# A change to a kernel

A Trainium2 kernel in Tile. Each change is traced through the code before it is run; then its result is given, and at the end why.

## The inputs

From the reference program:

~~~python
D_MODEL = 1024
BATCH = 1
SEQ = 512
DEPTH = 2
N_MIXERS = 2
N_A = (DEPTH + N_MIXERS - 1) // N_MIXERS
N_B = DEPTH // N_MIXERS
RWKV_HEAD = 64
RWKV_HEADS = D_MODEL // RWKV_HEAD
D_DECAY_LORA = max(32, int(round(1.8 * D_MODEL ** 0.5 / 32)) * 32)
D_AAA_LORA = max(32, int(round(1.8 * D_MODEL ** 0.5 / 32)) * 32)
D_MV_LORA = max(32, int(round(1.3 * D_MODEL ** 0.5 / 32)) * 32)
D_GATE_LORA = max(32, int(round(0.6 * D_MODEL ** 0.8 / 32)) * 32)
GN_EPS = RWKV_HEAD * 1e-5
ATT_HEADS = 16
ATT_HEAD_DIM = D_MODEL // ATT_HEADS
KV_LATENT = 128
IDX_HEADS = 8
IDX_DIM = 64
TOPK_MAX = 256
TOPK_DIV = 4
Q_BLOCK = 128
DSA_PROJ = ATT_HEADS * ATT_HEAD_DIM + KV_LATENT + IDX_HEADS * IDX_DIM + IDX_DIM + IDX_HEADS
REL_BUCKETS = 32
REL_MAX_DIST = 128
FFN_HIDDEN = -(-8 * D_MODEL // (3 * 256)) * 256
DEEPNORM_ALPHA = (2 * DEPTH) ** 0.25
DEEPNORM_BETA = (8 * DEPTH) ** -0.25
LN_EPS = 1e-5
DEPTH_2 = 1
HEAD_DIM = 64
N_HEADS_NSA = 8
N_KV_NSA = 2
N_HEADS_FOX = 8
def setup_inputs(seed=0):
    out = dict(first_inputs(seed))
    for name, value in second_inputs(seed + 1).items():
        if name != "x":
            out[name + "_2"] = value
    return out
def setup_inputs(seed=0):
    import zlib
    import numpy as np
    out = dict(_drawn_inputs(seed))
    spreads = {}
    factors = {'rwkv_w1': 8.0,
     'rwkv_w2': 8.0,
     'rwkv_a1': 4.354,
     'rwkv_a2': 4.32,
     'rwkv_k_k': 8.0,
     'rwkv_k_a': 6.0,
     'rwkv_lnx_g': 8.0,
     'rwkv_lnx_b': 5.192,
     'dsa_kv_norm': 6.871,
     'q_norm_nsa_2': 4.349,
     'k_norm_cmp_2': 7.334,
     'k_norm_slc_2': 7.906,
     'k_norm_win_2': 7.759,
     'cmp_pos_k_2': 8.0,
     'cmp_pos_v_2': 5.118,
     'q_norm_fox_2': 3.458,
     'k_norm_fox_2': 3.029,
     'ffn2_norm_2': 4.147,
     'ple_gate_norm_2': 26.316,
     'ple_norm_2': 10.834}
    for name, (base, spread) in spreads.items():
        noise = np.random.default_rng([zlib.crc32(name.encode()), seed]).standard_normal(out[name].shape)
        drawn = base * np.exp(spread * noise) if base else spread * noise
        out[name] = jnp.asarray(drawn.astype(out[name].dtype))
    for name, factor in factors.items():
        out[name] = (out[name] * factor).astype(out[name].dtype)
    return out
~~~

## The kernel

This version passes the check below. Parts that the changes do not touch are left out, as marked.

~~~python
from contextlib import ExitStack, contextmanager
from itertools import chain
import math
import numpy as np
import concourse.bass as bass
import concourse.tile as tile
from concourse import mybir
F32 = mybir.dt.float32
F32R = mybir.dt.float32r
BF = mybir.dt.bfloat16
AF = mybir.ActivationFunctionType
OP = mybir.AluOpType
AX = mybir.AxisListType
PSUM = bass.MemoryType.PSUM
DRAM = bass.MemoryType.DRAM
T = 512
D = 1024
NT = 4
KD = 8
FH = 2816
NH = FH // 128
EMH = math.exp(-0.5)
ALPHA = 4.0 ** 0.25
VECT = (["adab%d_%d" % (l, i) for l in range(2) for i in range(6)]
# ... lines 25 to 27 left out
ROWS = (["k_k", "k_a", "r_k", "lnx_g", "lnx_b"]
        + ["gt%d_%d" % (l, i) for l in range(2) for i in range(2)]
        + ["lng%d" % i for i in range(4)] + ["lnb%d" % i for i in range(4)] + ["plen"])
def host_consts():
    c = {}
    p = np.arange(128)
    c["ident"] = np.eye(128)
    c["cumu"] = np.where((p[:, None] // 64 == p[None, :] // 64) & (p[:, None] <= p[None, :]), -EMH, 0.0)
    s = p[:, None] % 64
    t = np.arange(64)[None, :]
    c["maska"] = np.concatenate([s < t] * 2 + [s <= t] * 2, 1)
    c["eye0"] = p[:, None] == t
    s = p[:, None] % 32
    t = np.arange(32)[None, :]
    for m in (1, 2, 4, 8, 16):
        c["lev%d" % m] = (s // (2 * m) == t // (2 * m)) & (s // m % 2 == 0) & (t // m % 2 == 1)
    c["eye32"] = s == t
    c["half"] = np.stack([p % 64 < 32, p % 64 >= 32], 1)
    t = np.arange(64)[None, :]
    s = p[:, None] % 64
    c["pair"] = (s == t) | (s == t // 32 * 32 + 31) & (t % 32 != 31)
    c["sel"] = np.broadcast_to(p[:, None] % 32 == 0, (128, 128))
    c["pcol"] = np.where(p[:, None] // 64 == np.arange(2)[None, :], -EMH, 0.0)
    c["mhalf"] = np.full((128, 8), -0.5)
    f = np.float32
    inv = f(500000.0) ** (-np.arange(0, 16, 2).astype(f) / f(16))
    ang = (np.arange(4)[None, :, None] * 128 + p[:, None, None]).astype(f) * inv
    cs, sn = np.cos(ang), np.sin(ang)
    c["cos"] = np.concatenate([cs, cs], 2).reshape(128, 64)
    c["sin"] = np.concatenate([-sn, sn], 2).reshape(128, 64)
    return c
def t5_onehot():
    f = np.float32
    n = 255 - np.arange(384)
    ok = (n >= 0) & (n < 128)
    nf = np.maximum(n, 1).astype(f)
    large = 16 + (np.log(nf / f(16)) / f(math.log(128 / 16)) * f(16)).astype(np.int32)
    b = np.where(n < 16, n, np.minimum(large, 31))
    k = np.arange(32)[:, None]
    return (((k == b) * 8.0 - (k == 31) * 8.0) * ok).astype(f)
_HC = host_consts()
CONST_OFF = {}
_o = 0
for _k, _v in _HC.items():
    CONST_OFF[_k] = (_o, _v.shape[1])
    _o += _v.shape[1]
CONST_W = _o
def pipe(gens, gap, filler=None, steps=1):
    gens = list(gens)
    live = []
    n = due = 0
    while gens or live:
        if gens and (n % gap == 0 or not live):
            live.append(gens.pop(0))
            n = 0
        n += 1
        for g in list(live):
            try:
                next(g)
            except StopIteration:
                live.remove(g)
        if filler is not None:
            due += steps
            while due >= 1:
                next(filler, None)
                due -= 1
    for _ in filler or ():
        pass
GAP = 10
STEPS = 1.6
NU = 4
MGAP = 2
MSTEPS = 1
CSTEPS = 1
FSTEPS = 2
LAG = 4
PTH = 4
PT = 3
EAT = 8
MNW = 4
PN = 8
PF = 3
AGAP = 4
TB = {"tmp": 12, "tc": 3, "ldR": 2, "ldK": 2, "ldV": 2, "ldG": 2, "th": 2, "uv": 3, "P": 6, "rn": 2, "bs": 2, "mn": 2,
      "vr": 2, "BK": 4, "bv": 5, "T1": 4, "FB": 1, "Nf": 3, "N": 2, "lev": 2, "Xt": 2, "X": 2, "Z": 3, "XF": 2}
CROWS = ("k_k", "k_a", "r_k", "lnx_b", "lnx_g")
class Net:
    def __init__(self, ctx, tc, I, out, dbg=None):
        self.ctx, self.tc, self.nc, self.I, self.out = ctx, tc, tc.nc, I, out
        self.dbg = dbg or {}
        nc = self.nc
        self.cp = ctx.enter_context(tc.tile_pool(name="cp", bufs=1))
        self.zp = ctx.enter_context(tc.tile_pool(name="zp", bufs=1))
        self.zh = self.zp.tile([128, KD, T], F32R, name="zh")
        self.zl = self.zp.tile([128, KD, T], F32R, name="zl")
        self.gp = ctx.enter_context(tc.tile_pool(name="gp", bufs=1))
        self.xp = ctx.enter_context(tc.tile_pool(name="xp", bufs=1))
        self.x = self.xroom(F32)
        self.rp = ctx.enter_context(tc.tile_pool(name="rp", bufs=1))
        self.gates = {}
        self.fins, self.live = [], []
        self.bn = {}
        self.lp = None
        self.share = self.nsplit = 0
        self.dp = ctx.enter_context(tc.tile_pool(name="dp", bufs=1, space=DRAM))
        self.xsave = self.dp.tile([128, NT, D], F32, name="xsave")
    def xroom(self, dt):
        return self.xp.tile([128, NT, D], dt, tag="x", name="x")
    def tick(self):
        for q in (self.fins, self.live):
            for g in list(q):
                if next(g, self) is self:
                    q.remove(g)
    def settle(self, left=0):
        while len(self.fins) > left:
            for _ in self.fins.pop(0):
                pass
    def finish(self):
        while self.live:
            self.tick()
    def ps(self, shape=(128, 512), dt=F32, tag="ps"):
        return self.pp.tile(list(shape), dt, tag=tag, name=tag, bufs=self.pb[tag])
    @contextmanager
    def banks(self, name, **pb):
        self.pb = pb
        with self.tc.tile_pool(name=name, bufs=8, space=PSUM) as self.pp:
            yield
    def setup(self):
        nc, I = self.nc, self.I
        self.cT = self.cp.tile([128, KD], F32, name="cT")
        nc.sync.dma_start(self.cT, I["cT"])
        self.vect = self.cp.tile([128, len(VECT), KD], F32, name="vect")
        nc.sync.dma_start(self.vect, I["vect"])
        ct = self.cp.tile([128, CONST_W], F32, name="consts")
        nc.sync.dma_start(ct, I["consts"])
        self.c = {k: ct[:, o:o + w] for k, (o, w) in CONST_OFF.items()}
        self.modT = self.cp.tile([128, 2, 6, KD], F32, name="modT")
        self.condb = self.cp.tile([128, KD, 32], F32, name="condb")
        cond = self.cp.tile([128, KD], F32, name="cond")
        nc.scalar.activation(cond, self.cT, AF.Silu)
        nc.vector.tensor_copy(self.condb, cond[:, :, None].to_broadcast([128, KD, 32]))
    def vec(self, name):
        return self.vect[:, VECT.index(name), :]
    def raw(self, src):
        n, out = src.shape[-1], []
        for h in range(0, n, 1024):
            r = self.rp.tile([128, 1024], F32, tag="raw", name="raw", bufs=4)
            self.nc.sync.dma_start(r[:, :min(n - h, 1024)], src[:, h:min(n, h + 1024)])
            out.append(r)
        return out
    def wslot(self, src, into=None):
        nc = self.nc
        n = src.shape[-1]
        out = []
        for h, r in enumerate(self.raw(src)):
            e = min(1024, n - h * 1024)
            hi, lo = into[h] if into else self.piece()
            self.split(r[:, :e], hi[:, :e], lo[:, :e])
            out.append((hi, lo))
        return out
    def piece(self):
        return tuple(self.wh.tile([128, 1024], F32R, tag=n, name=n, bufs=self.nw) for n in ("whi", "wlo"))
    def split(self, r, hi, lo):
        nc = self.nc
        nc.scalar.copy(hi, r)
        self.nsplit += 1
        if self.share and self.nsplit % self.share == 0:
            nc.gpsimd.tensor_tensor(lo, r, hi, op=OP.subtract)
        else:
            nc.vector.tensor_sub(lo, r, hi)
    def mm3(self, out, wh, wl, xh, xl, first, last):
        mm = self.nc.tensor.matmul
        mm(out, wh, xh, start=first, stop=False)
        mm(out, wh, xl, start=False, stop=False)
        mm(out, wl, xh, start=False, stop=last)
    def row(self, pool, name, eng=None, **k):
        t = pool.tile([128, D], F32, name="row_" + name, **k)
        i = ROWS.index(name)
        (eng or self.nc.gpsimd).dma_start(t, self.I["rows"][i:i + 1, :].to_broadcast([128, D]))
        return t
    def ada_chunk(self, l, ch):
# ... lines 209 to 216 left out
        row = self.gp.tile([128, 512], F32, tag="adarow", name="adarow", bufs=2)
# ... lines 218 to 235 left out
    def gate(self, l, part):
        key = (l, part)
        if key not in self.gates:
            self.gates[key] = self.row(self.gp, "gt%d_%d" % (l, part // 5), tag="gate", bufs=2)
        return self.gates[key]
    def ada(self, *chunks):
        for l, ch in chunks:
            yield from self.ada_chunk(l, ch)
    def rkv_tile(self, pool, p, q, t, w, xh, xl):
        o = self.ps((128, 256), tag="fil" if "fil" in self.pb else "ps")
        for k in range(KD):
            ws = slice((k % 4) * 256, (k % 4) * 256 + 256)
            wh, wl = w[k // 4]
            self.mm3(o, xh[:, k], xl[:, k], wh[:, ws], wl[:, ws], k == 0, k == KD - 1)
            if k % 2:
                yield
        f = pool.tile([128, 256], F32, tag="rkvo", name="rkvo", bufs=2)
        self.nc.scalar.copy(f, o)
        self.nc.sync.dma_start(self.rkv[p, q, t], f)
    def rwkv_proj(self):
        nc, tc, I = self.nc, self.tc, self.I
        self.rkv = self.dp.tile([3, 4, NT, 128, 256], F32, name="rkv")
        self.sag = self.dp.tile([3, NT, 128, 4, 256], F32, name="sag")
        self.xsd = self.dp.tile([2, 128, KD, 256], F32R, name="xsd")
        with ExitStack() as s:
            self.wh = s.enter_context(tc.tile_pool(name="wh0", bufs=1))
            self.nw, self.share = 4, 3
            pa = s.enter_context(tc.tile_pool(name="rwa", bufs=1))
            hinT = pa.tile([128, KD, T + 1], F32, name="hinT")
            xxT = pa.tile([128, KD, T], F32, name="xxT")
# ... lines 266 to 280 left out
            def modulate(ks, hf):
                for k in ks:
                    h = hinT[:, k, 1 + 256 * hf:257 + 256 * hf]
                    nc.scalar.activation(h, h, AF.Identity, scale=self.modT[:, 0, 1, k:k + 1],
                                         bias=self.modT[:, 0, 0, k:k + 1])
                    nc.vector.tensor_sub(xxT[:, k, half[hf]], hinT[:, k, 256 * hf:256 * hf + 256], h)
# ... lines 287 to 292 left out
            def mixed(p, hf, out=None):
# ... lines 294 to 298 left out
                for kq in range(2):
                    f = pa.tile([128, 4, 256], F32, name="xsf", bufs=2)
# ... lines 301 to 304 left out
                    if out == "dram":
                        hi, lo = (pa.tile([128, 4, 256], F32R, name=n, bufs=1) for n in ("xsh", "xsl"))
# ... lines 307 to 314 left out
            hwt = pa.tile([128, T], F32, name="hw")
            hw, hg2 = hwt[:65, :], hwt[96:, :]
            ha = pa.tile([65, T], F32, name="ha")
            hg = pa.tile([128, T], F32, name="hg")
            nc.gpsimd.memset(hwt, 1.0)
            nc.gpsimd.memset(ha, 1.0)
            w2t = pa.tile([128, D], F32, name="w2")
            w2, g2b = w2t[:65, :], w2t[96:, :]
            a2 = pa.tile([65, D], F32, name="a2")
            g2 = pa.tile([128, D], F32, name="g2")
# ... lines 325 to 340 left out
            for hf in range(2):
# ... lines 342 to 353 left out
                for t in (2 * hf, 2 * hf + 1):
                    tk = slice(t * 128, (t + 1) * 128)
                    for i, prods in enumerate((((hw, w2),), ((ha, a2),), ((hg, g2), (hg2, g2b)))):
                        for n in range(2):
# ... lines 358 to 361 left out
                            f = pa.tile([128, 512], F32, name="sago", bufs=2)
                            nc.scalar.activation(f, o, AF.Sigmoid if i < 2 else AF.Copy)
                            nc.sync.dma_start(self.sag[i, t, :, 2 * n:2 * n + 2], f.rearrange("p (q j) -> p q j", q=2))
            def tiles(p, q, hf, w, xs):
                for t in range(2):
                    tk = slice(t * 128, (t + 1) * 128)
                    for _ in self.rkv_tile(pa, p, q, 2 * hf + t, w, xs[0][:, :, tk], xs[1][:, :, tk]):
                        pass
# ... lines 370 to 389 left out
        nc, I = self.nc, self.I
# ... lines 391 to 412 left out
    def ple_proj(self, pool, w):
        nc, I = self.nc, self.I
        self.pes = self.dp.tile([4, NT, 128, 256], F32, name="pes")
        self.pss = self.cp.tile([128, NT, 4], F32, name="pss")
        self.wslot(I["ple_wp"], w)
        yield
        for t in range(NT):
            if t % 2 == 0:
                p, = self.raw(I["pT"])
                p = p.rearrange("p (k t) -> p k t", k=2)[:, :, t * 128:t * 128 + 256]
                ph, pl = (pool.tile([128, 2, 256], F32R, name=n, bufs=1) for n in ("ph", "pl"))
# ... lines 424 to 426 left out
            for q in range(4):
# ... lines 428 to 432 left out
                f = pool.tile([128, 256], F32, tag="rkvo", name="pe", bufs=2)
# ... lines 434 to 436 left out
    def rwkv(self):
        nc, tc, I = self.nc, self.tc, self.I
        with ExitStack() as s:
            pe = s.enter_context(tc.tile_pool(name="rwe", bufs=1))
            rows = [pe.tile([128, D], F32, name=n) for n in CROWS]
            with self.banks("pp1", ps=6, acc=2):
                self.rwkv_proj()
            with self.banks("pp2", ps=5, acc=2, fil=1):
                self.rwkv_core(s, s.enter_context(tc.tile_pool(name="rwc", bufs=1)), rows)
    def rwkv_core(self, s, pl, rows):
        nc, tc, I, c = self.nc, self.tc, self.I, self.c
        mm = nc.tensor.matmul
        kkb, kab, rkb, lbb, lgb = rows
        u = s.enter_context(tc.tile_pool(name="rwu", bufs=4))
        W = 256
        def tmp(n="tmp"):
            return u.tile([128, W], F32, tag=n, name=n, bufs=TB[n])
        def hv(t):
            return t.rearrange("p (h j) -> p h j", h=4)
        def bc(ap, n=64):
            return ap[:, :, None].to_broadcast([ap.shape[0], ap.shape[1], n])
        h2 = (slice(0, 64), slice(64, 128))
        quads = [slice(32 * g, 32 * g + 32) for g in range(4)]
        SV = [pl.tile([128, 2, 4, 64], F32, name="SV%d" % i) for i in range(4)]
        U0 = [[pl.tile([128, 4, 64], F32, name="U0_%d%d" % (i, k)) for k in range(2)] for i in range(2)]
        T2 = [pl.tile([128, 4, 2, 64], F32, name="T2_%d" % i) for i in range(NU)]
# ... lines 463 to 472 left out
        def ut(shape, name, tag=None):
            return u.tile(list(shape), F32, tag=tag or name, name=name, bufs=TB[tag or name])
        def unit(tt, hq):
# ... lines 476 to 485 left out
            R, K, V = [ut([128, W], n) for n in ("ldR", "ldK", "ldV")]
# ... lines 487 to 511 left out
            P = ut([64, 4, 2], "P")
# ... lines 513 to 538 left out
            BK = ut([128, 2, W], "BK")
# ... lines 540 to 553 left out
            FB = ut([64, 4, 2, 128], "FB")
# ... lines 555 to 589 left out
            N = ut([128, 4, 32], "N")
# ... lines 591 to 593 left out
            def blk(name):
                return ut([128, 4, 32], name)
            def level(m):
                n = blk("lev")
                nc.gpsimd.tensor_tensor(n, N, c["lev%d" % m][:, None, :].to_broadcast([128, 4, 32]), op=OP.mult)
                return n
# ... lines 600 to 604 left out
            for m in (2, 4, 8, 16):
# ... lines 606 to 611 left out
                Z = blk("Z")
# ... lines 613 to 626 left out
            XF = ut([128, 4, 64], "XF")
# ... lines 628 to 680 left out
            G = ut([128, W], "ldG")
# ... lines 682 to 718 left out
    def weights(self, name, nw=6):
        self.nw = nw
        return self.tc.tile_pool(name=name, bufs=1)
    def rest(self, upto):
        nc, tc, I, ctx = self.nc, self.tc, self.I, self.ctx
        with self.weights("wh1") as self.wh, ExitStack() as st:
            with self.banks("pp3", ps=6, acc=2):
                with tc.tile_pool(name="ep0", bufs=1) as self.lp:
# ... lines 727 to 739 left out
            with self.banks("pp5", ps=6, acc=2):
                with tc.tile_pool(name="ep1", bufs=1) as self.lp:
# ... lines 742 to 755 left out
        with self.banks("pp8", ps=6, acc=2), self.weights("wh3") as self.wh, tc.tile_pool(name="ep3", bufs=1) as self.lp:
# ... lines 757 to 759 left out
    def dump(self, name, upto, at):
        if upto == at and name in self.dbg:
            self.nc.sync.dma_start(self.dbg[name], self.x)
    def ln_fold(self, l, i):
        nc = self.nc
        part = (4, 3) if i == 0 else (1, 0)
        m = l if i == 0 else l + 1
        sc, sh = (self.modT[:, m, p, :] for p in part)
        A = self.xp.tile([128, KD], F32, tag="foldA", name="foldA", bufs=2)
        B = self.xp.tile([128, KD], F32, tag="foldB", name="foldB", bufs=2)
        n = 2 * l + i
        nc.vector.tensor_mul(A, self.vec("lng%d" % n), sc)
        nc.vector.tensor_mul(B, self.vec("lnb%d" % n), sc)
        nc.vector.tensor_add(B, B, sh)
        return A, B
# ... lines 775 to 793 left out
    def tz(self, name):
        if name == "zf":
            return self.gp.tile([128, 512], F32, tag="adarow", name=name, bufs=2)
        if self.lp is None:
            return self.gp.tile([128, D], F32, tag="gate", name=name, bufs=2)
        return self.lp.tile([128, D], F32, tag=name, name=name, bufs=2)
    def stats(self, t, h, y):
        if h == 0:
            self.bn[t] = self.lp.tile([128, 2, 6], F32, tag="bnst", name="bnst", bufs=5)
        self.nc.vector.bn_stats(self.bn[t][:, h, :], self.x[:, t, h * 512:(h + 1) * 512])
    def moments(self, t, eps):
        mv = self.lp.tile([128, 2], F32, tag="bnmv", name="bnmv", bufs=2)
        self.nc.vector.bn_aggr(mv, self.bn[t])
        rs = self.lp.tile([128, 2], F32, tag="bnrs", name="bnrs", bufs=2)
        self.nc.vector.tensor_scalar_add(rs[:, 0:1], mv[:, 1:2], eps)
        self.nc.gpsimd.tensor_tensor(rs[:, 0:1], rs[:, 0:1], self.c["mhalf"][:, 0:1], op=OP.pow)
        self.nc.vector.tensor_scalar_mul(rs[:, 1:2], mv[:, 0:1], -1.0)
        return rs
# ... lines 812 to 815 left out
        def half(t, h, y):
            s = slice(h * 512, (h + 1) * 512)
            nc.vector.tensor_mul(y, y, gt[:, s])
            x = self.x[:, t, s]
            nc.vector.scalar_tensor_tensor(x, x, ALPHA, y, op0=OP.mult, op1=OP.add)
        def fin(t):
            if not rows:
                rows.extend(self.row(self.lp, nm % n, tag="lnrow", bufs=2) for nm in ("lng%d", "lnb%d"))
            x = self.x[:, t, :]
            rs = self.moments(t, 1e-5)
            nc.vector.tensor_mul(rs[:, 1:2], rs[:, 1:2], rs[:, 0:1])
            nc.scalar.activation(x[:, :512], x[:, :512], AF.Identity, scale=rs[:, 0:1], bias=rs[:, 1:2])
            nc.vector.tensor_scalar(x[:, 512:], x[:, 512:], rs[:, 0:1], rs[:, 1:2], op0=OP.mult, op1=OP.add)
            yield
            self.to_zT(t, x, A, B)
            yield
        def affine():
            for t in range(NT):
                x = self.x[:, t, :]
                for h, eng in ((0, nc.vector), (1, nc.vector)):
                    s = slice(h * 512, (h + 1) * 512)
                    eng.tensor_tensor(x[:, s], x[:, s], rows[0][:, s], op=OP.mult)
                    eng.tensor_tensor(x[:, s], x[:, s], rows[1][:, s], op=OP.add)
                if i == 0:
                    nc.sync.dma_start(self.xsave[:, t, :], x)
# ... lines 841 to 862 left out
    def ffn(self, wgu, wd, ends, after=None):
# ... lines 864 to 890 left out
        def gate_up(js):
# ... lines 892 to 904 left out
            for j in js:
                pg, pu = ps[j]
                h = self.fp.tile([128, T], F32, tag="hid", name="hid", bufs=2)
# ... lines 908 to 910 left out
        def keep(j, h):
            hh = self.fp.tile([128, T], F32R, tag="hidh", name="hidh", bufs=5)
            hl = self.fp.tile([128, T], F32R, tag="hidl", name="hidl", bufs=5)
            nc.scalar.copy(hh, h)
            nc.vector.tensor_sub(hl, h, hh)
            hid[j] = (hh, hl)
        zs = [self.fp.tile([128, 4, 4, 256], F32R, name=n) for n in ("zsh", "zsl")]
# ... lines 918 to 935 left out
        def gate_up7(j, tail):
# ... lines 937 to 952 left out
            def prod(o, p, h, z, first):
                for k in range(4):
                    s = slice(h * 512 + k * 128, h * 512 + k * 128 + 128)
                    for i, (x, y) in enumerate(((p[0], z[0]), (p[0], z[1]), (p[1], z[0]))):
                        nc.tensor.matmul(o, x[:, s], y[k], start=first and k + i == 0, stop=k + i == 5,
                                         skip_group_check=not first)
            h, g = (self.fp.tile([128, 2, 256], F32, tag=n, name=n, bufs=2) for n in ("hid", "hid2"))
# ... lines 960 to 972 left out
            def rest():
                prod(u, p1, 0, zt(1), False)
                nc.scalar.copy(g[:, 1], u)
                yield
                prod(u, p3, 0, zt(2), False)
                nc.scalar.activation(h, h, AF.Silu)
                nc.vector.tensor_add(g[:, 1], g[:, 1], g[:, 0])
                nc.vector.tensor_mul(h[:, 0], h[:, 0], u)
                nc.vector.tensor_mul(h[:, 1], h[:, 1], g[:, 1])
                keep(j, h.rearrange("p i t -> p (i t)"))
# ... lines 983 to 986 left out
        for _ in sums():
# ... lines 988 to 996 left out
        for _ in tail:
            pass
        down(len(groups) - 1)
    def block_ffn(self, l, fin, after):
        nc = self.nc
        with self.tc.tile_pool(name="fp", bufs=1) as self.fp:
            gt = self.gate(l, 5)
            def first(t, h, y):
                if t == 0 and h == 0:
                    self.x = self.xroom(F32)
                nc.scalar.copy(self.x[:, t, h * 512:(h + 1) * 512], y)
            def mid(t, h, y):
                a = self.x[:, t, h * 512:(h + 1) * 512]
                nc.vector.tensor_add(a, a, y)
            def before(t):
                x = self.tz("zn")
                nc.sync.dma_start(x, self.xsave[:, t, :])
                for h in range(2):
                    s = slice(h * 512, (h + 1) * 512)
                    a = self.x[:, t, s]
                    nc.vector.tensor_mul(a, a, gt[:, s])
                    nc.vector.scalar_tensor_tensor(a, x[:, s], ALPHA, a, op0=OP.mult, op1=OP.add)
            def last(t, h, y):
                s = slice(h * 512, (h + 1) * 512)
                a = self.x[:, t, s]
                nc.vector.tensor_mul(y, y, gt[:, s])
                nc.vector.tensor_add(a, a, y)
            self.ffn(self.I["gu%d" % l], self.I["wd%d" % l], (first, mid, last, before, fin), after)
    def add_x(self, t, h, y, scale=1.0):
        x = self.x[:, t, h * 512:(h + 1) * 512]
        self.nc.vector.scalar_tensor_tensor(x, y, scale, x, op0=OP.mult, op1=OP.add)
    def half_ffn(self, i, fin):
        def end(t, h, y):
            self.add_x(t, h, y, 0.5)
        with self.tc.tile_pool(name="fp", bufs=1) as self.fp:
            self.ffn(self.I["gu2_%d" % i], self.I["wd2_%d" % i], (end, end, end, lambda t: None, fin))
    def rstd(self, ss, n, eps=1e-6):
        nc = self.nc
        nc.vector.tensor_scalar(ss, ss, 1.0 / n, eps, op0=OP.mult, op1=OP.add)
        nc.gpsimd.tensor_tensor(ss, ss, self.c["mhalf"][:, :1].to_broadcast([128, ss.shape[1]]), op=OP.pow)
    def rms(self, name):
        nc = self.nc
        sums = {}
        def part(t, h, room):
            if h == 0:
                sums[t] = self.xp.tile([128, 2], F32, tag="rmss", name="rmss", bufs=5)
            nc.scalar.activation(room, self.x[:, t, h * 512:(h + 1) * 512], AF.Square, accum_out=sums[t][:, h:h + 1])
        def fin(t):
            zn, ss = self.tz("zn"), sums[t]
            x, rs = self.x[:, t, :], ss[:, 0:1]
            nc.vector.tensor_add(rs, rs, ss[:, 1:2])
            self.rstd(rs, D)
            for h in range(2):
                s = slice(h * 512, (h + 1) * 512)
                nc.scalar.activation(zn[:, s], x[:, s], AF.Copy, scale=rs)
            yield
            yield
            self.to_zT(t, zn, self.vec(name))
# ... lines 1055 to 1060 left out
        def fin(t):
            if not rows:
                rows.extend(self.row(self.lp, nm, tag="lnrow", bufs=2) for nm in ("lng3", "lnb3"))
            rs = self.moments(t, 1e-5)
            room = self.tz("zn")
            for h in range(2):
                s = slice(h * 512, (h + 1) * 512)
                x = self.x[:, t, s]
                nc.vector.scalar_tensor_tensor(x, x, rs[:, 1:2], rows[0][:, s], op0=OP.add, op1=OP.mult)
                nc.vector.scalar_tensor_tensor(x, x, rs[:, 0:1], rows[1][:, s], op0=OP.mult, op1=OP.add)
                then.part(t, h, room[:, s])
            yield from then(t)
        fin.part = self.stats
        return fin
    def mixer(self):
        nc, tc, I, c = self.nc, self.tc, self.I, self.c
        with ExitStack() as st:
            m = st.enter_context(tc.tile_pool(name="mp", bufs=1))
            self.qa = m.tile([128, 8, T], F32R, name="qa")
            self.kn = [m.tile([128, 2, 2, T], F32R, name="kn%d" % b) for b in range(2)]
            self.vn = [m.tile([128, NT, 128], F32, name="vn%d" % b) for b in range(2)]
            self.qf, self.kf = (m.tile([128, 4, T], F32, name=n) for n in ("qf", "kf"))
            self.vf = m.tile([128, NT, 512], F32, name="vf")
            self.mp = m
            self.tok = [m.tile([128, 16, 2, 32], F32, tag="tok", name="tok", bufs=2) for b in range(2)]
            self.kc = m.tile([128, 2, 2, 32], F32R, name="kc")
            self.vc = m.tile([128, 2, 4, 64], F32, name="vc")
            nc.gpsimd.memset(self.vc, 0.0)
            self.ga = m.tile([128, NT, 24], F32, name="ga")
            self.lf = m.tile([128, NT, 2, 32], F32, name="lf")
            self.gain = m.tile([128, 6, 64], F32, name="gain")
            nc.gpsimd.dma_start(self.gain, I["hgain"][None].to_broadcast([128, 6, 64]))
            self.gcol = m.tile([128, 2], F32, name="gcol")
# ... lines 1094 to 1098 left out
            with self.weights("wh2", MNW) as self.wh, tc.tile_pool(name="mt", bufs=1) as self.mt:
                self.mix_proj(filler)
            self.mix_att(filler)
    def heads(self, x, y, n, gain=None):
        nc, mt = self.nc, self.mt
        hv = lambda a: a.rearrange("p (h j) -> p h j", h=n)
        sq = self.gp.tile([128, n * 64], F32, tag="adarow", name="hsq", bufs=2)
        ss = mt.tile([128, n], F32, tag="hss", name="hss", bufs=3)
        nc.scalar.activation(sq, x, AF.Square)
        nc.vector.reduce_sum(ss, hv(sq), axis=AX.X)
        self.rstd(ss, 64)
        nc.vector.tensor_mul(hv(y), hv(x), ss[:, :, None].to_broadcast([128, n, 64]))
        if gain is not None:
            nc.gpsimd.tensor_tensor(hv(y), hv(y), self.gain[:, gain:gain + 1, :].to_broadcast([128, n, 64]), op=OP.mult)
    def rope(self, y, n, t):
        nc, mt = self.nc, self.mt
        x = y.rearrange("p (h j) -> p h j", h=n)
        a, b = (mt.tile([128, n, 16], F32, tag="rp%d%d" % (n, i), name="rp", bufs=2) for i in range(2))
        cs, sn = (self.c[k][:, None, t * 16:t * 16 + 16] for k in ("cos", "sin"))
        g = (nc.vector if n == 2 else nc.gpsimd).tensor_tensor
        g(a, x[:, :, :16], cs.to_broadcast([128, n, 16]), op=OP.mult)
        g(b[:, :, :8], x[:, :, 8:16], sn[:, :, :8].to_broadcast([128, n, 8]), op=OP.mult)
        g(b[:, :, 8:], x[:, :, :8], sn[:, :, 8:].to_broadcast([128, n, 8]), op=OP.mult)
        g(x[:, :, :16], a, b, op=OP.add)
    def mix_proj(self, filler):
        nc, I, c, mt = self.nc, self.I, self.c, self.mt
# ... lines 1125 to 1137 left out
        def flip(src, n, tag="ps"):
            pt = self.ps((128, n, 128), tag=tag)
            for i in range(n):
                nc.tensor.transpose(pt[:, i, :], src[:, i * 128:(i + 1) * 128], c["ident"])
            return pt
        def keys(b, x, t, tk):
            k = mt.tile([128, 128], F32, name="kst", bufs=2)
            self.heads(x, k, 2, 2 + b)
            self.rope(k, 2, t)
            kd = mt.tile([128, 2, 2, 64], F32, name="kd", bufs=2)
            nc.vector.tensor_copy(kd, k.rearrange("p (g j) -> p g j", g=2)[:, :, None, :].to_broadcast([128, 2, 2, 64]))
            yield
            yield
            pt = flip(kd.rearrange("p g e j -> p (g e j)"), 2)
            nc.scalar.copy(self.kn[b][:, 0, :, tk], pt)
            nc.vector.tensor_sub(self.kn[b][:, 1, :, tk], pt, self.kn[b][:, 0, :, tk])
        toks = [self.ps(tag="acc") for _ in range(2)]
        def kv(t, o, tk):
            y = mt.tile([128, 256], F32, name="kvt", bufs=2)
# ... lines 1157 to 1173 left out
        def qn(t, o, tk):
            y = mt.tile([128, 512], F32, name="qt", bufs=3)
            self.heads(o, y, 8, 0)
            self.rope(y, 8, t)
            yield
            yield
            yield
            pt = flip(y, 4)
            for e in range(2):
                hs, ls = slice(64 * e, 64 * e + 64), slice(64 - 64 * e, 128 - 64 * e)
                nc.scalar.copy(self.qa[hs, e::2, tk], pt[hs])
                nc.vector.tensor_sub(self.qa[ls, e::2, tk], pt[hs], self.qa[hs, e::2, tk])
        def kw(t, o, tk):
# ... lines 1187 to 1195 left out
            a = mt.tile([128, NT, 8], F32, name="fa")
# ... lines 1197 to 1209 left out
    def fox_proj(self):
        nc, I, c = self.nc, self.I, self.c
# ... lines 1212 to 1214 left out
        def flip(y, dst, tk, i):
            pt = self.ps((128, 2, 128), tag="fil")
            for k in range(2):
                nc.tensor.transpose(pt[:, k, :], y[:, k * 128:(k + 1) * 128], c["ident"])
            nc.scalar.activation(dst[:, :, tk], pt, AF.Copy, scale=self.gcol[:, i:i + 1])
            yield
        sets = [(q, p) for q in range(2) for p in range(3)]
        def split(r, g):
            self.split(r[g], *ws[g])
# ... lines 1224 to 1228 left out
        for (q, p), after in zip(sets, sets[1:] + [None]):
            for t in range(NT):
# ... lines 1231 to 1247 left out
                else:
                    y = self.gp.tile([128, 256], F32, tag="gate", name="qt", bufs=2)
# ... lines 1250 to 1257 left out
        nc, I, c = self.nc, self.I, self.c
# ... lines 1259 to 1313 left out
    def mix_att(self, filler):
        nc, tc, I, c = self.nc, self.tc, self.I, self.c
        mm = nc.tensor.matmul
        with ExitStack() as st:
            w = st.enter_context(tc.tile_pool(name="ma", bufs=1))
            on, of = (w.tile([128, NT, T], F32, name=n) for n in ("on", "of"))
            idb = w.tile([128, 128], BF, name="idb2")
            nc.vector.tensor_copy(idb, c["ident"])
            mb = w.tile([128, 128], BF, name="mb")
# ... lines 1323 to 1325 left out
            mc = w.tile([128, NT, 32], F32, name="mcm")
# ... lines 1327 to 1329 left out
            cs = w.tile([128, T], F32R, name="cs")
            hs8 = w.tile([128, 8], F32R, name="hs8")
            def sums():
                tri = w.tile([128, T], F32, tag="pn", name="tri", bufs=PN)
# ... lines 1334 to 1344 left out
                cl = w.tile([128, T], F32R, tag="pn", name="cl", bufs=PN)
# ... lines 1346 to 1349 left out
            def soft(o, n, p, sm):
                mx = w.tile([128, 1], F32, tag="mx", name="mx", bufs=4)
                nc.vector.reduce_max(mx, o[:, :n], axis=AX.X)
                nc.vector.tensor_scalar_mul(mx, mx, -0.125)
                nc.scalar.activation(p[:, :n], o[:, :n], AF.Exp, scale=0.125, bias=mx, accum_out=sm)
            def flip(t, ps):
                k = NT // (t + 1)
                for i in range(0, len(ps), k):
                    pt = self.ps((128, k, t + 1, 128))
                    for e, p in enumerate(ps[i:i + k]):
                        for j in range(t + 1):
                            nc.tensor.transpose(pt[:, e, j, :], p[:, j * 128:(j + 1) * 128], c["ident"])
                    n = min(k, len(ps) - i)
                    th = w.tile([128, k, t + 1, 128], F32, tag="pT", name="pT", bufs=PT)
                    turn[0] += 1
                    (nc.vector.tensor_copy if turn[0] % 2 == 0 else nc.scalar.copy)(th[:, :n], pt[:, :n])
                    yield [th[:, e] for e in range(n)]
            def logits(t, *parts):
                n = (t + 1) * 128
                o = self.ps()
                for i, (q, k) in enumerate(parts):
                    mm(o[:, :n], q, k[:, :n], start=(i == 0), stop=(i == len(parts) - 1))
                    if i == 0:
                        mm(o[:, n - 128:n], idb, mb, start=False, stop=False)
                return o
            compressed, turn = set(), [0]
            count = {(k, t): 0 for k in (0, 4) for t in range(NT)}
            def cmp(t):
                tk = slice(t * 128, (t + 1) * 128)
                pc = w.tile([128, 8, 32], F32, tag="pc", name="pc", bufs=2)
# ... lines 1380 to 1387 left out
                mx = w.tile([128, 8], F32, tag="mxc", name="mxc", bufs=2)
# ... lines 1389 to 1392 left out
                sm = w.tile([128, 8], F32, tag="smc", name="smc", bufs=2)
# ... lines 1394 to 1401 left out
                pct = self.mp.tile([128, 2, 128], F32, tag="tok", name="pct", bufs=2)
# ... lines 1403 to 1413 left out
            def gate(t):
                return self.ga[:, t, :].rearrange("p (h b) -> p h b", b=3)
            def nsa(t, i):
# ... lines 1417 to 1420 left out
                sm = w.tile([128, 2, 2], F32, tag="sm", name="sm", bufs=4)
                for b in range(2):
                    for e in range(2):
# ... lines 1424 to 1426 left out
                        p = w.tile([128, T], F32, tag="pn", name="pn", bufs=PN)
# ... lines 1428 to 1452 left out
            def fox(t, i):
# ... lines 1454 to 1458 left out
                sm = w.tile([128, 2], F32, tag="smf", name="smf", bufs=4)
                for e in range(2):
# ... lines 1461 to 1463 left out
                    p = w.tile([128, T], F32, tag="pf", name="pf", bufs=PF)
# ... lines 1465 to 1482 left out
            def norm(t, y, k0):
# ... lines 1484 to 1488 left out
                sq = w.tile([128, T], F32, tag="pn", name="nsq", bufs=PN)
                rs = w.tile([128, 1], F32, tag="nrs", name="nrs", bufs=2)
# ... lines 1491 to 1511 left out
    def ple(self):
        nc, I = self.nc, self.I
        with self.tc.tile_pool(name="ple", bufs=1) as p:
            row = self.row(p, "plen")
            rs = p.tile([128, NT], F32, name="ers")
            nc.vector.reduce_sum(rs, self.pss, axis=AX.X)
            self.rstd(rs, D)
            ee = [p.tile([128, D], F32, name="ee%d" % t) for t in range(NT)]
# ... lines 1520 to 1523 left out
            def half(t, n, y):
                s = slice(n * 512, (n + 1) * 512)
                g = p.tile([128, 512], F32, name="pg", bufs=3)
                nc.scalar.activation(g, y, AF.Sigmoid)
                nc.vector.tensor_mul(g, g, ee[t][:, s])
                nc.vector.tensor_add(g, g, self.x[:, t, s])
                nc.sync.dma_start(self.out[0, t * 128:(t + 1) * 128, s], g)
            self.out_proj(I["ple_wg"], (half, None))
    def proj_tiles(self, ws):
        os = [self.ps() for _ in ws]
        part = len(ws) > 1
        for ci, c in enumerate((slice(0, 256), slice(256, 512)) if part else (slice(0, 512),)):
            if part:
                self.settle(2 - 2 * ci)
            for o, w in zip(os, ws):
                for k in range(KD):
                    s = slice(k * 128, (k + 1) * 128)
                    self.mm3(o[:, c], w[0][:, s], w[1][:, s], self.zh[:, k, c], self.zl[:, k, c], k == 0, k == KD - 1)
                self.tick()
        return os
    def dsa_bias(self):
        nc = self.nc
        self.toep = self.dp.tile([16, 128, 384], F32, name="toep")
        with self.tc.tile_pool(name="tb", bufs=1) as p:
            rb = p.tile([32, 16], F32, name="rb")
            oh = p.tile([32, 384], F32, name="oh")
# ... lines 1550 to 1553 left out
            r = p.tile([16, 384], F32, name="toer")
            nc.scalar.copy(r, o[:16, :384])
            nc.gpsimd.dma_start(self.toep, r[:, None, :].to_broadcast([16, 128, 384]))
    def dsa_proj(self, st, outs):
        nc, tc, I, c = self.nc, self.tc, self.I, self.c
        pa = st.enter_context(tc.tile_pool(name="dsa", bufs=1))
        o = self.op = {}
        def new(name, shape, dt=F32):
            o[name] = pa.tile(list(shape), dt, name=name)
            return o[name]
# ... lines 1564 to 1566 left out
        qT, kt = new("qT", [128, 8, T]), new("kt", [128, NT, 128])
        kfh, kfl = new("kfh", [128, T], F32R), new("kfl", [128, T], F32R)
        o["masks"] = [pa.tile([128, (t + 1) * 128], BF, name="mask%d" % t) for t in range(NT)]
        idb, kidx = new("idb", [128, 128], BF), new("kidx", [128, T])
        wi, qi = new("wi", [128, NT, 8]), new("qi", [128, 4, T])
        masks = o["masks"]
        o["ready"] = [0]
        op, mm = o, nc.tensor.matmul
        def index():
            for t in range(1, NT):
                n = (t + 1) * 128
                w = pa.tile([128, T], F32, tag="work", name="work", bufs=1)[:, :n]
                for h in range(8):
                    hs = slice(64 * (h % 2), 64 * (h % 2) + 64)
                    o = self.ps()
                    mm(o[:, :n], qi[hs, h // 2, t * 128:n], kidx[hs, :n], start=True, stop=True)
                    rl = o
                    nc.scalar.activation(rl[:, :n], o[:, :n], AF.Relu)
                    if h == 0:
                        nc.vector.tensor_scalar(w, rl[:, :n], wi[:, t, h:h + 1], 0.0, op0=OP.mult, op1=OP.add)
                    else:
                        nc.vector.scalar_tensor_tensor(w, rl[:, :n], wi[:, t, h:h + 1], w, op0=OP.mult, op1=OP.add)
                    yield
                d = w[:, n - 128:]
                nc.gpsimd.affine_select(d, d, pattern=[[-1, 128]], compare_op=OP.is_ge, fill=-1e30,
                                        base=0, channel_multiplier=1)
                yield
                for r in range(16):
                    m8 = pa.tile([128, 8], F32, tag="m8", name="m8", bufs=2)
                    nc.vector.max(m8, w)
                    nc.vector.match_replace(w, m8, w, -3e38)
                    if r % 2:
                        yield
                nc.vector.tensor_scalar(masks[t], w, -2.9e38, -1e30, op0=OP.is_gt, op1=OP.mult)
                op["ready"][0] = t
                yield
        nc.gpsimd.memset(masks[0], 0.0)
        nc.gpsimd.affine_select(masks[0], masks[0], pattern=[[-1, 128]], compare_op=OP.is_ge, fill=-1e30,
                                base=0, channel_multiplier=1)
        o["index"] = index()
        with tc.tile_pool(name="idx", bufs=1) as pi:
            nkv = pi.tile([128, 128], F32, name="nkv")
            nc.gpsimd.dma_start(nkv, I["kv_norm"].to_broadcast([128, 128]))
            kv = pi.tile([128, T], F32, name="kv")
            nc.scalar.copy(kv, outs[0])
            nc.vector.tensor_copy(kidx[:64], outs[1][:64])
            nc.scalar.copy(kidx[64:], outs[1][:64])
            wT = pi.tile([128, T], F32, name="wT")
            nc.vector.tensor_copy(wT[64:72], outs[1][64:72])
            for j in range(4):
                (nc.vector.tensor_copy if j % 2 else nc.scalar.copy)(qi[:, j, :], outs[2 + j])
            nc.vector.tensor_copy(idb, c["ident"])
            def latent():
                pt = self.ps((128, NT, 128), tag="acc")
                for t in range(NT):
                    nc.tensor.transpose(pt[:, t, :], kv[:, t * 128:(t + 1) * 128], c["ident"])
                sq = pi.tile([128, 128], F32, name="ksq", bufs=2)
                ss = pi.tile([128, NT], F32, name="kss")
                for t in range(NT):
                    nc.scalar.activation(sq, pt[:, t, :], AF.Square, accum_out=ss[:, t:t + 1])
                self.rstd(ss, 128)
                yield
                for t in range(NT):
                    nc.vector.scalar_tensor_tensor(kt[:, t, :], pt[:, t, :], ss[:, t:t + 1], nkv,
                                                   op0=OP.mult, op1=OP.mult)
                pw = self.ps((128, NT, 8), tag="acc")
                for t in range(NT):
                    nc.tensor.transpose(pw[:, t, :], wT[64:72, t * 128:(t + 1) * 128], c["ident"][64:72, 64:72])
                nc.vector.tensor_scalar_mul(wi, pw, 8 ** -0.5 * 64 ** -0.5)
                yield
                yield
                pt = self.ps(tag="acc")
                for t in range(NT):
                    nc.tensor.transpose(pt[:, t * 128:(t + 1) * 128], kt[:, t, :], c["ident"])
                nc.scalar.copy(kfh, pt)
                nc.vector.tensor_sub(kfl, pt, kfh)
            self.live.append(latent())
            for j in range(4):
                for i, w in enumerate(self.wslot(I["dsa_w"][3 + j])):
                    (nc.vector.tensor_copy if i else nc.scalar.copy)(qT[:, 2 * j + i, :], self.proj_tiles([w])[0])
                    for _ in range(2 if j > 0 else 0):
                        next(o["index"])
            self.finish()
    def dsa_att(self, st):
        nc, tc, I, c, o_ = self.nc, self.tc, self.I, self.c, self.op
        mm = nc.tensor.matmul
        wuk, wuv, qT, kt, kfh, kfl, masks, idb, ready = (
            o_[n] for n in ("wuk", "wuv", "qT", "kt", "kfh", "kfl", "masks", "idb", "ready"))
        pb = st.enter_context(tc.tile_pool(name="att", bufs=1))
        f = lambda x: x.rearrange("p h t -> p (h t)")
        def attend(t, g):
            while ready[0] < t:
                next(filler, None)
            n = (t + 1) * 128
            tk = slice(t * 128, (t + 1) * 128)
            nb = min(n, 256)
            bias = pb.tile([128, 4, 256], F32, name="bias", bufs=3)
            a = self.toep[:]
            nc.sync.dma_start(bias[:, :, 256 - nb:],
                              bass.AP(tensor=a.tensor, offset=a.offset + g * 4 * 128 * 384 + 127 + 256 - nb,
                                      ap=[[383, 128], [128 * 384, 4], [1, nb]]))
            l2 = self.wh.tile([128, 2, 4, 128], F32R, tag="whi", name="lat", bufs=self.nw)
            lh, ll = l2[:, 0], l2[:, 1]
            for e in range(2):
                pl = self.ps((128, 2, 128))
                hs = slice(64 * e, 64 * e + 64)
                for i in range(2):
                    mm(pl[:, i, :], wuk[hs, 2 * g + i, :], qT[hs, 2 * g + i, tk], start=True, stop=True)
                nc.scalar.copy(lh[:, e::2], pl)
                nc.vector.tensor_sub(ll[:, e::2], pl, lh[:, e::2])
            yield
            mx = pb.tile([128, 4], F32, name="mx", bufs=3)
            m0 = pb.tile([128, 4], F32, name="m0", bufs=3) if n > 256 else None
            sm = pb.tile([128, 4], F32, name="sm", bufs=3)
            ps = []
            for i in range(4):
                o = self.ps()
                mm(o[:, :n], lh[:, i, :], kfh[:, :n], start=True, stop=False)
                mm(o[:, :n], lh[:, i, :], kfl[:, :n], start=False, stop=False)
                mm(o[:, :n], ll[:, i, :], kfh[:, :n], start=False, stop=False)
                mm(o[:, :n], idb, masks[t], start=False, stop=True)
                yield
                start = -3e38
                if n > 256:
                    start = m0[:, i:i + 1]
                    nc.vector.reduce_max(start, o[:, :n - 256], axis=AX.X)
                nc.vector.tensor_tensor_reduce(out=o[:, n - nb:n], in0=o[:, n - nb:n], in1=bias[:, i, 256 - nb:],
                                               scale=1.0, scalar=start, op0=OP.add, op1=OP.max,
                                               accum_out=mx[:, i:i + 1])
                nc.vector.tensor_scalar_mul(mx[:, i:i + 1], mx[:, i:i + 1], -0.125)
                if i % 2 == 0:
                    pair = self.wh.tile([128, 2, T], F32, tag="wlo", name="p", bufs=self.nw)
                p = pair[:, i % 2]
                nc.scalar.activation(p[:, :n], o[:, :n], AF.Exp, scale=0.125, bias=mx[:, i:i + 1],
                                     accum_out=sm[:, i:i + 1])
                ps.append(p)
                yield
            po = self.ps(tag="acc")
            for j in range(t + 1):
                pt = self.ps((128, 4, 128))
                for i in range(4):
                    nc.tensor.transpose(pt[:, i, :], ps[i][:, j * 128:(j + 1) * 128], c["ident"])
                th = pb.tile([128, 4, 128], F32, name="pth", bufs=PTH)
                (nc.vector.tensor_copy if t == 3 and j % 2 else nc.scalar.copy)(th, pt)
                yield
                mm(po, kt[:, j, :], f(th), start=(j == 0), stop=(j == t))
                yield
            ol = pb.tile([128, 4, 128], F32, name="ol", bufs=2)
            nc.scalar.copy(f(ol), po)
            yield
            po = self.ps((128, 4, 64))
            for i in range(4):
                mm(po[:, i, :], ol[:, i, :], wuv[:, 4 * g + i, :], start=True, stop=True)
            nc.vector.reciprocal(sm, sm)
            zt = pb.tile([128, 4, 64], F32, name="zt", bufs=2)
            nc.vector.tensor_mul(zt, po, sm[:, :, None].to_broadcast([128, 4, 64]))
            yield
            pz = self.ps((128, 2, 128))
            for i in range(2):
                nc.tensor.transpose(pz[:, i, :], zt[:, 2 * i:2 * i + 2].rearrange("p h j -> p (h j)"), c["ident"])
            zs = (slice(None), slice(2 * g, 2 * g + 2), tk)
# ... lines 1728 to 1730 left out
        filler = chain(o_["index"], self.ada((1, 4), (1, 5), (1, 10), (1, 11)))
        pipe([attend(t, g) for t in range(NT) for g in range(4)], AGAP, filler)
def body(ctx, tc, I, out, dbg=None, upto=99):
    n = Net(ctx, tc, I, out, dbg)
    n.setup()
    n.rwkv()
    n.rest(upto)
def layout(inp):
    g = {k: np.asarray(v) for k, v in inp.items()}
    A = {}
# ... lines 1741 to 1795 left out
    ps = [cols(1, 2, 3, 4), cols(0), cols(5, 6, 7, 11)]
    ps[2] = np.concatenate([ps[2], np.zeros((D, 224), np.float32)], 1)
# ... lines 1798 to 1803 left out
    A["gcol"] = cc(np.stack([np.tile(g[n][0], 2) for n in ("q_norm_fox_2", "k_norm_fox_2")], 1))
# ... lines 1805 to 1820 left out
def kernel(**inputs):
    import concourse.bacc as bacc
    from concourse.bass_utils import run_bass_kernel_spmd
    arrays = layout(inputs)
    nc = bacc.Bacc("TRN2", target_bir_lowering=False, num_devices=1)
    I = {k: nc.dram_tensor("in_" + k, a.shape, F32, kind="ExternalInput").ap() for k, a in arrays.items()}
    out = nc.dram_tensor("out", (1, T, D), F32, kind="ExternalOutput").ap()
    with tile.TileContext(nc) as tc, ExitStack() as ctx:
        body(ctx, tc, I, out)
    r = run_bass_kernel_spmd(nc, [{"in_" + k: a for k, a in arrays.items()}], core_ids=[0])
    return r.results[0]["out"]
~~~

## The check

Each version is built for the chip and then run in the instruction-level simulator with its race detector on. The run must end, and the outputs must be finite and agree with the reference within bounds. A version can fail by a data race, a semaphore race, a deadlock, NaN or inf, wrong values, a read of memory that it has not written, or a refusal by the build. The simulator fills memory that was never written with NaN and refuses most reads of bytes that still belong to an earlier tile. Tile gives a tile its slot at its first write; tiles of one tag take their slots in the order in which the code first writes them, while other ready work may be reordered; a deadlock over slots is found when the kernel is built.

## Change 1, to the kernel above

~~~diff
--- before.py
+++ after.py
@@ -107,7 +107,7 @@
 MNW = 4
 PN = 8
 PF = 3
-AGAP = 4
+AGAP = 5
 TB = {"tmp": 12, "tc": 3, "ldR": 2, "ldK": 2, "ldV": 2, "ldG": 2, "th": 2, "uv": 3, "P": 6, "rn": 2, "bs": 2, "mn": 2,
       "vr": 2, "BK": 4, "bv": 5, "T1": 4, "FB": 1, "Nf": 3, "N": 2, "lev": 2, "Xt": 2, "X": 2, "Z": 3, "XF": 2}
 CROWS = ("k_k", "k_a", "r_k", "lnx_b", "lnx_g")
@@ -1644,7 +1644,7 @@
             for j in range(4):
                 for i, w in enumerate(self.wslot(I["dsa_w"][3 + j])):
                     (nc.vector.tensor_copy if i else nc.scalar.copy)(qT[:, 2 * j + i, :], self.proj_tiles([w])[0])
-                    for _ in range(2 if j > 0 else 0):
+                    for _ in range(4 if j > 0 else 0):
                         next(o["index"])
             self.finish()
     def dsa_att(self, st):
~~~

### Trace

1. Hunks in order.
 - `AGAP = 4` becomes `5`. It is the gap of `pipe(...)` in `dsa_att`, so it touches how the 16 `attend(t, g)` generators interleave over tags `bias`, `mx`, `m0`, `sm`, `lat` (whi), `p` (wlo), `pth`, `ol`, `zt`, and PSUM tags `ps` and `acc`.
 - `range(2 if j > 0 else 0)` becomes `range(4 ...)`. More `index()` steps are traced inside `dsa_proj`, touching `work`, `m8`, `ps`, `masks[t]` and `ready`.

2. Count of index steps. One `t` yields 8 (heads), 1 (after `affine_select`), 8 (odd `r` of 16) and 1 (after `ready`), which is 18. Three values of `t` give 54. `qT[:, 2 * j + i, :]` with 8 slots and four `j` gives `i` in 0..1, so j = 1, 2, 3 make six visits. Formerly 12 `next` calls, now 24. Can a bare `next` raise StopIteration? 24 is below 54, so no.

3. Where the 24 steps stop. Visits 1 to 4 cover steps 1 to 16, still t = 1. Visit 5 covers 17 to 20: step 17 ends the `match_replace` rounds, step 18 writes `masks[1]` and sets `ready` to 1, steps 19 and 20 are heads 0 and 1 of t = 2. Visit 6 stops after head 5. The generator then continues in `chain(o_["index"], ...)`, heads 6 and 7 first, with its local `w` intact.

4. Is `wi` written before index reads it? `latent()` is appended to `live` before the loop, and each `proj_tiles([w])` ticks once. Tick 1 (j=0, i=0) runs through `rstd`. Tick 2 (j=0, i=1) writes `kt` and `wi`. The first index step follows tick 3. `nc.vector.tensor_scalar_mul(wi, pw, ...)` therefore precedes it in code, and Tile orders the read. `qi` and both halves of `kidx` are written above the loop.

5. `work` has `bufs=1`. The t = 2 tile is first written at step 19. Last reader of the t = 1 tile: `nc.vector.tensor_scalar(masks[t], w, ...)`, step 18, earlier in code and on the same engine. The release depends on nothing later. `m8` has two slots with each pair of users adjacent; no cycle arises.

6. Lifetimes across the closing of pool `idx`. `work`, `m8`, `masks`, `qi`, `kidx`, `wi` all come from `pa`, entered on `st`, not from `pi`. A generator suspended mid-t touches nothing that `pi` owned. `wT`, `kv`, `nkv` belong to `latent`, which ends at tick 4 (j=1, i=1), before `idx` closes.

7. PSUM `ps` inside `dsa_proj`. Each index head takes one tile, written by one matmul, relu'd in place, then read with `w`, an SBUF tensor, so the vector instruction has only one PSUM input. The projection's tile is already copied into `qT` before the steps run. Four head tiles in a burst need at most four of the slots, and each is freed by its own two consumers. `latent` uses `acc` instead. No ring of waits.

8. `ready` in `attend`: `while ready[0] < t`. It now enters at 1; 30 index steps remain. With one filler step per round and gap 5, t = 1 begins at round 20 and t = 2 at about 40. Twelve steps finish t = 2 and thirty finish t = 3, so the loop seldom or never turns, and it cannot run dry since index sets 3 before the chain ends.

9. Does gap 5 break a slot count? For t = 3 an attend has roughly 20 stages, so about four are live, against five before. `bias` (3): successor k+3 starts 15 stages later; the last read is near stage 10. `mx`, `m0` follow the same span. `sm` (3): first written near stage 4, read last by the final `tensor_mul` near stage 20; k+3 first writes near stage 15 + 4, thus could overlap by a stage.

10. Can that overlap close a cycle? The later `exp` would wait on the earlier `reciprocal`/`tensor_mul`, which need the earlier `ol` and `wuv` matmuls. Those are earlier work, already fed by `th` and `kt`, with the `ps` and `acc` tiles of earlier generators draining. At gap 4 the same write came at 12 + 4, further ahead; the new gap shrinks the overlap. `p` takes two of six `wlo` slots per attend; k+3's first `p` falls near stage 18 or 19, while the last transposes of k lie near stage 17. `acc` (2): k+2 is ten stages later, and one `po` spans about eight. All margins widen.

11. The ada filler begins at round 31 rather than about 43. `ada_chunk` is partly left out, so its tags cannot be traced in full; its printed row uses `adarow` with two slots, not used in `attend`'s printed lines.

12. Weighing: arithmetic is unchanged and every moved read follows its writer. The riskiest new access is the second `work` tile and early `masks[1]` in `dsa_proj`, closed by the `tensor_scalar(masks[t], w, ...)` line preceding it. The forecast is that it passes, with the unseen ada lines as remaining doubt.

Verdict before the run: it passes the check (chance of passing: 92 in 100).

### Result

The version passed the check.

## Why change 1 passed

A near version deadlocked:

~~~text
DeadlockException: Deadlock detected!
Tile sm_14199 (needed by I-14222, InstActivation from kernel.py::1700) is waiting for a slot of tag 'sm' (without tag= or offset=, a tile's tag is its name) of pool 'att' (bufs=3); all of that tag's slots are held by sm_14057, sm_14098, sm_14147.
Tile ps_14321 (needed by I-14322, InstMatmult from kernel.py::1684) is waiting for a slot of tag 'ps' (without tag= or offset=, a tile's tag is its name) of pool 'pp4' (bufs=5); all of that tag's slots are held by ps_14200, ps_14253, ps_14258, ps_14265, ps_14316.
[cut]
~~~

From that version to this one:

~~~diff
--- before.py
+++ after.py
@@ -108,5 +108,5 @@
 PN = 8
 PF = 3
-AGAP = 2
+AGAP = 5
 TB = {"tmp": 12, "tc": 3, "ldR": 2, "ldK": 2, "ldV": 2, "ldG": 2, "th": 2, "uv": 3, "P": 6, "rn": 2, "bs": 2, "mn": 2,
       "vr": 2, "BK": 4, "bv": 5, "T1": 4, "FB": 1, "Nf": 3, "N": 2, "lev": 2, "Xt": 2, "X": 2, "Z": 3, "XF": 2}
@@ -1645,5 +1645,5 @@
                 for i, w in enumerate(self.wslot(I["dsa_w"][3 + j])):
                     (nc.vector.tensor_copy if i else nc.scalar.copy)(qT[:, 2 * j + i, :], self.proj_tiles([w])[0])
-                    for _ in range(3 if j > 1 else 0):
+                    for _ in range(4 if j > 0 else 0):
                         next(o["index"])
             self.finish()
~~~

The weak place is tag `sm` in `attend`, with three slots. For t = 3, counting stages between yields, the first `exp` writes `sm` in stage 3 and `nc.vector.tensor_mul(zt, po, sm...)` reads it last in stage 19. The generator three places later starts 3 × AGAP rounds on. With `AGAP = 5` its first `sm` write comes at 15 + 3 = 18, one stage before the slot is freed; with `AGAP = 2` it comes at 6 + 3 = 9, ten stages before. For t = 0 the last read is in stage 13, so gap 2 overlaps there too, by four stages, while gap 5 does not.

The near version's message shows the result. `sm_14199`, needed by the activation, waits while three tiles hold `sm`; `ps_14321`, needed by the first matmul of a logits tile, waits while five tiles hold `ps`. An old attend frees `sm` only after `nc.vector.tensor_mul(zt, po, sm...)`, whose `po = self.ps((128, 4, 64))` is itself a `ps` tile, while logits that no `exp` could consume held slots; `ps_14200`, numbered right after `sm_14199`, is the first logits tile of the blocked attend. The rule, from the message and Tile's in-order slots per tag: work that frees one tag must not need a second tag filled by work waiting on the first.

At gap 5 the blocked successor has only its first logits tile traced when the old attend reaches its stage 19 `po`, so the rest of `ps` can turn over. `AGAP = 5` is the line that keeps this right. The `range(4 ...)` count adds no slot ring; its effect alone is not run.

On a chip. No chip run of this version is shown, and a pass in the simulator leaves that open.

The trace in hindsight. The forecast was right. Steps 9 and 10 decided it: they singled out `sm`, found a one-stage overlap and said a wider gap shrinks it. Their approximate stages recount to 3 and 19 for `sm`, and to 18 against 16 for `p`, which therefore does not overlap. Step 10 stayed thin: it said `ps` tiles were "draining" without counting how many `ps` slots the blocked logits hold, which is what the near version's message names. Steps 2, 3 and 8 recount correctly: 24 of 54 index steps, `ready` at 1, 30 left. Step 11 rested on the left-out part of `ada_chunk`; the result settles that doubt for the simulator only.

To carry over. When the stagger of pipelined generators changes, compare for each small tag of which a generator takes one tile the first write of the generator `bufs` places later with the last read of the earlier one. Where they overlap, count the slots of the other tags that the blocked work holds and the earlier one still needs.
